# A change to a kernel

A Trainium2 kernel in Tile for eight cores. Each change is traced through the code before it is run; then its result is given, and at the end why.

## The inputs

From the reference program:

~~~python
D_MODEL = 1024
BATCH = 1
SEQ = 512
DEPTH = 1
CHUNK = 64
N_MIXERS = 2
N_GDN_LAYERS = (DEPTH + N_MIXERS - 1) // N_MIXERS
N_SB_LAYERS = DEPTH // N_MIXERS
GDN_HEAD_DIM = 128
GDN_QK_HEADS = D_MODEL // GDN_HEAD_DIM
GDN_V_HEADS = 2 * GDN_QK_HEADS
GDN_KEY_DIM = GDN_QK_HEADS * GDN_HEAD_DIM
GDN_VAL_DIM = GDN_V_HEADS * GDN_HEAD_DIM
GDN_CONV_DIM = 2 * GDN_KEY_DIM + GDN_VAL_DIM
GDN_IN_DIM = GDN_CONV_DIM + GDN_VAL_DIM + 2 * GDN_V_HEADS
CONV_WIDTH = 4
SB_HEAD_DIM = 64
SB_HEADS = D_MODEL // SB_HEAD_DIM
Q_BLOCK = 128
FFN_HIDDEN = -(-(8 * D_MODEL) // (3 * 256)) * 256
EPS = 1e-6
kernel_name = "hybrid_gdn_stickbreaking_trunk"
_drawn_inputs = setup_float32
def setup_float32(seed: int = 0) -> dict:
    key = jax.random.key(0)
    ks = jax.random.split(key, 20)
    nrm = jax.random.normal
    f32 = jnp.float32
    x = nrm(ks[0], (BATCH, SEQ, D_MODEL), f32)
    gdn_w_in = nrm(ks[1], (N_GDN_LAYERS, D_MODEL, GDN_IN_DIM), f32) * D_MODEL ** -0.5
    gdn_conv_w = nrm(ks[2], (N_GDN_LAYERS, GDN_CONV_DIM, CONV_WIDTH), f32) * CONV_WIDTH ** -0.5
    gdn_a_log = jnp.log(jax.random.uniform(ks[3], (N_GDN_LAYERS, GDN_V_HEADS), f32, 1.0, 16.0))
    dt = jnp.exp(jax.random.uniform(ks[4], (N_GDN_LAYERS, GDN_V_HEADS), f32,
                                    math.log(1e-3), math.log(1e-1)))
    gdn_dt_bias = dt + jnp.log(-jnp.expm1(-dt))
    gdn_norm_w = 1.0 + 0.02 * nrm(ks[5], (N_GDN_LAYERS, GDN_HEAD_DIM), f32)
    gdn_w_out = nrm(ks[6], (N_GDN_LAYERS, GDN_VAL_DIM, D_MODEL), f32) * GDN_VAL_DIM ** -0.5
    sb_w_qkv = nrm(ks[7], (N_SB_LAYERS, D_MODEL, 3 * D_MODEL), f32) * D_MODEL ** -0.5
    sb_w_o = nrm(ks[8], (N_SB_LAYERS, D_MODEL, D_MODEL), f32) * D_MODEL ** -0.5
    mix_norm_w = 1.0 + 0.02 * nrm(ks[9], (DEPTH, D_MODEL), f32)
    ffn_norm_w = 1.0 + 0.02 * nrm(ks[10], (DEPTH, D_MODEL), f32)
    ffn_w_gate = nrm(ks[11], (DEPTH, D_MODEL, FFN_HIDDEN), f32) * D_MODEL ** -0.5
    ffn_w_up = nrm(ks[12], (DEPTH, D_MODEL, FFN_HIDDEN), f32) * D_MODEL ** -0.5
    ffn_w_down = nrm(ks[13], (DEPTH, FFN_HIDDEN, D_MODEL), f32) * FFN_HIDDEN ** -0.5
    final_norm_w = 1.0 + 0.02 * nrm(ks[14], (D_MODEL,), f32)
    return {"x": x, "gdn_w_in": gdn_w_in, "gdn_conv_w": gdn_conv_w, "gdn_a_log": gdn_a_log,
            "gdn_dt_bias": gdn_dt_bias, "gdn_norm_w": gdn_norm_w, "gdn_w_out": gdn_w_out,
            "sb_w_qkv": sb_w_qkv, "sb_w_o": sb_w_o, "mix_norm_w": mix_norm_w,
            "ffn_norm_w": ffn_norm_w, "ffn_w_gate": ffn_w_gate, "ffn_w_up": ffn_w_up,
            "ffn_w_down": ffn_w_down, "final_norm_w": final_norm_w}
def setup_float32(seed=0):
    import zlib
    import numpy as np
    out = dict(_drawn_inputs(seed))
    spreads = {}
    factors = {'gdn_norm_w': 4.45, 'mix_norm_w': 2.993, 'ffn_norm_w': 4.415, 'final_norm_w': 2.871}
    for name, (base, spread) in spreads.items():
        noise = np.random.default_rng([zlib.crc32(name.encode()), seed]).standard_normal(out[name].shape)
        drawn = base * np.exp(spread * noise) if base else spread * noise
        out[name] = __import__('jax').numpy.asarray(drawn.astype(out[name].dtype))
    for name, factor in factors.items():
        out[name] = (out[name] * factor).astype(out[name].dtype)
    return out
def setup_inputs():
    return {k: jnp.asarray(v).astype(jnp.bfloat16) for k, v in setup_float32(0).items()}
~~~

## The kernel

This version passes the check below. Parts that the changes do not touch are left out, as marked.

~~~python
import contextlib
from concourse import mybir, masks
import concourse.bass as bass
from concourse.kernels.custom_comms import mesh
from concourse.kernels.custom_comms.operand import DstId, remote_transfer
from concourse.libnrt import PhysicalAddress, get_dma_mask_from_physical, logical_to_physical_core_id
AF = mybir.ActivationFunctionType
ALU = mybir.AluOpType
BF = mybir.dt.bfloat16
F32 = mybir.dt.float32
G8 = [list(range(8))]
EPS = 1e-6
def input_shard_spec():
    return {
        "ffn_w_gate": (None, None, "hbm"),
        "ffn_w_up": (None, None, "hbm"),
        "ffn_w_down": (None, "hbm", None),
    }
def bc(ap, axis, n):
    a = ap.unsqueeze(axis)
    shp = list(a.shape)
    shp[axis] = n
    return a.broadcast_to(shp)
def phys(arm, rank):
    return logical_to_physical_core_id(arm.logical - arm.logical % 8 + rank, arm.node_id_4 & 1, trn_type="TRN2")
def send(cc, arm, rank, pieces):
    to = phys(arm, rank)
    mask = get_dma_mask_from_physical(arm.pa.phys, to)
    pa = PhysicalAddress.from_phys(to)
    for src, dst, sem in pieces:
        cc.remote_dma_fused([remote_transfer(dst_ids=[DstId(rid=pa.rid, pnc=pa.pnc)], dma_engine_mask=mask, remote_sem=sem.sem, src=src, dst=dst)])
def incs_at(arm, rank, senders):
    return sum(get_dma_mask_from_physical(phys(arm, r), phys(arm, rank)).bit_count() for r in senders)
def kernel(tc, ins, outs):
    nc = tc.nc
    V, S, P, T = nc.vector, nc.scalar, nc.gpsimd, nc.tensor
    x = ins["x"][0]
    w_in = ins["gdn_w_in"][0].rearrange("(k p) n -> p k n", p=128)
    with tc.sbuf_pool(name="sb", bufs=1) as sb, tc.psum_pool(name="ps", bufs=8) as pp:
        def tl(shape, dt, name, tag=None):
            if tag:
                return sb.tile(shape, dt, name=name, tag=tag)
            return sb.tile(shape, dt, name=name)
        def bank(name, dt=F32, shape=None, tag="t"):
            return pp.tile(shape or [128, 512], dt, name=name, tag=tag, bufs={"t": 4, "f": 3, "s": 1}[tag])
# ... lines 46 to 83 left out
        G = [(0, 4), (4, 8), (8, 11)]
# ... lines 85 to 90 left out
        def loadd(i, n, tag):
            t = tl([128, n, 1024], BF, f"wd{i}", tag)
            for j in range(n):
                wd[i + j] = t[:, j]
                nc.sync.dma_start(t[:, j], wdr[:, i + j, :])
        HS = [slice(0, 64), slice(64, 128)]
        E = mybir.EngineType
        v42 = lambda t: t.rearrange("p (n h) -> p n h", h=2)
        idb = tl([128, 128], BF, "idb")
# ... lines 100 to 110 left out
        nw = tl([128, 28], F32, "nw")
# ... lines 112 to 120 left out
        def mkdg(eng, g):
            eng.tensor_tensor(dg[:, g], bc(idb[:], 1, 4), bc(cw[:, g, :], 2, 128), ALU.mult)
        def proj(gi, w, tag="f"):
            p = bank("pproj", tag=tag)
            for k in range(8):
                T.matmul(p[:], w[:, k, :], hT[:, k, :], start=(k == 0), stop=(k == 7))
            V.tensor_tensor(pj[:, gi, 3:515], p[:], rb[:], ALU.mult)
        def dummy(n):
            for _ in range(n):
                T.matmul(pwarm[:], warm[:, 0:128], warm[:], start=True, stop=True)
        b16 = tl([128, 128], BF, "b16")
        b32 = tl([128, 128], BF, "b32")
        def blockdiag(b, n):
            nb_ = 128 // n
            P.memset(b[:], 1.0)
            v = b[:].rearrange("p (a f) -> p a f", f=n)
            P.affine_select(out=v, in_=v, compare_op=ALU.is_ge, fill=0.0, base=0, pattern=[[-n, nb_], [0, n]], channel_multiplier=1)
            P.affine_select(out=v, in_=v, compare_op=ALU.is_ge, fill=0.0, base=n - 1, pattern=[[n, nb_], [0, n]], channel_multiplier=-1)
        with tc.manual_schedule(engines={E.PE, E.Activation, E.DVE, E.Pool}):
# ... lines 140 to 144 left out
            V.memset(pj[:, :, 0:3], 0.0)
            masks.make_identity(nc, idb[:])
            P.memset(mhalf[:], -0.5)
            P.memset(Ub[:], 1.0)
# ... lines 149 to 154 left out
            dummy(6)
            pnw = bank("pnw", BF, [128, 28], "f")
            pt = {}
            for hf in range(2):
                for kk in range(2):
                    pt[hf, kk] = bank(f"pt{hf}{kk}", BF, [128, 4, 256])
            def xtr(n):
                for k in range(8):
                    T.transpose(pt[n // 2, k // 4][:, k % 4, (n % 2) * 128 : (n % 2) * 128 + 128], xt[n][:, k * 128 : (k + 1) * 128], idb[:])
            def xsq(n):
                junk = sb.tile([128, 1024], BF, name="junk", bufs=1)
                S.activation(junk[:], xt[n][:], AF.Square, scale=1.0 / 32, accum_out=ssx[:, n : n + 1])
            def xr(a, b):
                P.tensor_scalar(ssx[:, a:b], ssx[:, a:b], EPS, None, ALU.add)
                P.tensor_tensor(rx[:, a:b], ssx[:, a:b], mhalf[:, a:b], ALU.pow)
            def xev(eng, hf, k):
                cs = slice(hf * 256, hf * 256 + 256)
                src = pt[hf, k // 4][:, k % 4, :]
                if eng is S:
                    S.activation(hT[:, k, cs], src, AF.Copy, scale=nw[:, 20 + k : 21 + k])
                else:
                    V.tensor_scalar(hT[:, k, cs], src, nw[:, 20 + k : 21 + k], None, ALU.mult)
            xtr(0)
            T.transpose(pnw[:, 20:28], mxn[:], idb[0:8, 0:8])
            junk0 = tl([128, 1024], BF, "junk0", "QT")
            V.scalar_tensor_tensor(junk0[:], xt[0][:], 1.0 / 1024, xt[0][:], ALU.mult, ALU.mult, accum_out=ssx[:, 0:1])
            V.tensor_copy(nw[:, 20:28], pnw[:, 20:28])
            xtr(1)
            P.tensor_tensor(Lb[:], BDb[:], Ub[:], ALU.subtract)
            P.memset(mi[:], 0.0)
            P.memset(ms[:], 0.0)
            for hs in HS:
                P.affine_select(out=ms[hs], in_=ms[hs], compare_op=ALU.is_gt, fill=-30000.0, base=0, pattern=[[-1, 64]], channel_multiplier=1)
            for k in range(8):
# ... lines 189 to 192 left out
            xsq(2)
            for hs in HS:
                P.affine_select(out=mi[hs], in_=mi[hs], compare_op=ALU.is_ge, fill=-30000.0, base=0, pattern=[[1, 64]], channel_multiplier=-1)
            blockdiag(b16, 16)
# ... lines 197 to 201 left out
            xr(3, 4)
            for hs in HS:
                P.tensor_copy(L64[hs], Lb[hs, hs])
            for k in range(4, 8):
# ... lines 206 to 208 left out
            V.tensor_tensor(rxl[:], rx[:], rxh[:], ALU.subtract)
            for hs in HS:
                P.tensor_copy(U64[hs], Ub[hs, hs])
            P.memset(halfb[:], 0.0)
# ... lines 213 to 219 left out
            P.memset(mplus[:], 0.5)
            for hs in HS:
                P.tensor_copy(m16[hs], b16[hs, hs])
                P.tensor_copy(id64[hs], idb[hs, hs])
                P.tensor_tensor(m32[hs], b32[hs, hs], b16[hs, hs], ALU.subtract)
                P.tensor_tensor(m64[hs], ones[hs, hs], b32[hs, hs], ALU.subtract)
# ... lines 226 to 228 left out
            def kproj(hf, ks):
                cs = slice(hf * 256, hf * 256 + 256)
                for k in ks:
                    T.matmul(pk_[:, cs], wk[:, k, :], hT[:, k, cs], start=(k == 0), stop=(k == 7))
            def baproj(hf):
                for n in (2 * hf, 2 * hf + 1):
                    for k in range(8):
                        T.matmul(pba[:, n, :], hT[:, k, n * 128 : (n + 1) * 128], wba[:, k, :], start=(k == 0), stop=(k == 7))
            def rbmm(ns):
                for n in ns:
                    T.matmul(prb[:, n * 128 : (n + 1) * 128], rxh[:, n : n + 1].broadcast_to([128, 128]), idb[:], start=True, stop=False)
                    T.matmul(prb[:, n * 128 : (n + 1) * 128], rxl[:, n : n + 1].broadcast_to([128, 128]), idb[:], start=False, stop=True)
            kproj(0, range(8))
            baproj(0)
# ... lines 243 to 246 left out
            pEi = bank("pEi", F32, [128, 8, 64])
            T.matmul(pEs[:], idb[:], bc(ms[:], 1, 8), start=True, stop=False)
            T.matmul(pEi[:], idb[:], bc(mi[:], 1, 8), start=True, stop=False)
            u = tl([128, 2, 4, 2], F32, "u")
            V.tensor_tensor(u[:, 0], pba[:, :, 2:4], bc(rx[:], 2, 2), ALU.mult)
            V.scalar_tensor_tensor(u[:, 1], pba[:, :, 0:2], -1.0, bc(rx[:], 2, 2), ALU.mult, ALU.mult)
            V.tensor_tensor(u[:, 0], u[:, 0], bc(dt_b[:], 1, 4), ALU.add)
            uf = u[:].rearrange("p a n h -> p (a n h)")
            ua = tl([128, 16], F32, "ua")
            V.scalar_tensor_tensor(ua[:], uf, -1.0, uf, ALU.mult, ALU.max)
            for hf in range(2):
                cs = slice(hf * 256, hf * 256 + 256)
                S.activation(rb[:, cs], prb[:, cs], AF.Copy)
                V.tensor_tensor(pj[:, 1, 3 + hf * 256 : 259 + hf * 256], pk_[:, cs], rb[:, cs], ALU.mult)
            eA = tl([128, 2], F32, "eA")
# ... lines 262 to 265 left out
            sp = tl([128, 16], F32, "sp")
            V.scalar_tensor_tensor(sp[:], uf, 0.0, ua[:], ALU.max, ALU.add)
            g = tl([128, 8], F32, "g")
            gb = tl([128, 8], BF, "gb")
            gl = tl([128, 8], BF, "gl")
            lb = tl([128, 2, 8], BF, "lb")
            V.scalar_tensor_tensor(v42(gb[:]), v42(sp[:, 0:8]), -1.0, bc(eA[:], 1, 4), ALU.mult, ALU.mult)
            gL = tl([128, 8, 64], BF, "gL", "BT")
            gU = tl([128, 8, 64], BF, "gU", "W2")
            st = tl([128, 7, 8], F32, "st")
# ... lines 276 to 285 left out
            pck = bank("pck")
            kth = tl([128, 512], F32, "kth", "W1")
            kT = tl([128, 512], BF, "kT", "kT")
            sqk = tl([128, 512], BF, "sqk")
            c0, c1 = slice(0, 256), slice(256, 512)
            bv = [bank("pv0"), None]
            def vproj(h, ks):
                for k in ks:
                    T.matmul(bv[h][:], wv[:, k, 128 * h : 128 * h + 128], hT[:, k, :], start=(k == 0), stop=(k == 7))
# ... lines 295 to 299 left out
            for i in range(2):
                T.matmul(pEs[:], idb[:], bc(lb[:, i], 2, 64), start=False, stop=False)
            vproj(0, range(2, 3))
            T.matmul(pEs[:], Ub[:], gL[:], start=False, stop=True)
            vproj(0, range(3, 4))
            ex = tl([128, 7, 8], F32, "ex")
# ... lines 306 to 313 left out
            S.activation(Es[:], pEs[:], AF.Exp)
            V.scalar_tensor_tensor(kT[:, c0], kth[:, c0], 1.0, pck[:, c0], ALU.add, ALU.mult)
            V.scalar_tensor_tensor(kT[:, c1], kth[:, c1], 1.0, pck[:, c1], ALU.add, ALU.mult)
            V.tensor_tensor(sqk[:, c0], kT[:, c0], kT[:, c0], ALU.mult)
            S.activation(sqk[:, c1], kT[:, c1], AF.Square)
            for n in range(4):
                for c in range(2):
                    ks = kT[:, n * 128 + c * 64 : n * 128 + c * 64 + 64]
                    T.matmul(pKK[HS[c], n, :], ks, ks, start=True, stop=True)
            vproj(0, range(4, 5))
            for n in range(4):
                T.matmul(psk[:, n : n + 1], sqk[:, n * 128 : (n + 1) * 128], ones[:, 0:1], start=True, stop=True)
            for i, lh in enumerate((Ub[:], BDb[:], halfb[:, 0, :], halfb[:, 1, :])):
                T.matmul(pst[:, 8 * i : 8 * i + 8], lh, gb[:], start=True, stop=False)
                T.matmul(pst[:, 8 * i : 8 * i + 8], lh, gl[:], start=False, stop=True)
            T.matmul(pEi[:], Lb[:], gU[:], start=False, stop=True)
            pkr = bank("pkr", BF, [128, 4, 128])
            for n in range(4):
                T.transpose(pkr[:, n, :], kT[:, n * 128 : (n + 1) * 128], idb[:])
            vproj(0, range(5, 8))
            bv[1] = None
            Esv = Es[:].rearrange("p (n h) j -> p n h j", h=2)
            V.tensor_scalar(rk2[:], psk[:], -1.0, -4 * EPS, ALU.mult, ALU.add)
            V.reciprocal(rk2[:], rk2[:])
            def mkN(i):
                for n in (2 * i, 2 * i + 1):
                    V.scalar_tensor_tensor(Ns[i][:, 2 * (n % 2) : 2 * (n % 2) + 2, :], bc(pKK[:, n, :], 1, 2), rk2[:, n : n + 1], Esv[:, n], ALU.mult, ALU.mult)
            mkN(0)
            V.tensor_copy(st[:, 0:4, :].rearrange("p a b -> p (a b)"), pst[:, 0:32])
            V.tensor_tensor(st[:, 6], st[:, 0], st[:, 5], ALU.add)
            V.tensor_tensor(st[:, 4], st[:, 1], st[:, 0], ALU.subtract)
            mkN(1)
# ... lines 346 to 348 left out
            nbg = tl([128, 8], BF, "nbg")
            S.activation(kr[:], pkr[:], AF.Copy)
            S.activation(Ei[:].rearrange("p n h j -> p (n h) j"), pEi[:], AF.Exp)
            S.activation(ex[:].rearrange("p a b -> p (a b)"), st[:].rearrange("p a b -> p (a b)"), AF.Exp)
            S.preload_act_table_set("silu_and_others")
            P.tensor_scalar(rk[:], rk2[:], -1.0, None, ALU.mult)
            P.tensor_tensor(rk[:], rk[:], mplus[:], ALU.pow)
            kbn = tl([128, 8, 128], BF, "kbn", "kbn")
            dE = tl([128, 8, 64], BF, "dE")
            def mm(out, lhsT, rhs, start=True, stop=True):
                for m in range(4):
                    for c in range(2):
                        T.matmul(out[HS[c], m, :], lhsT[HS[c], m, :], rhs[HS[c], m, :], start=start, stop=(start or m == 3))
            def pb(name, dt=F32):
                return bank(name, dt, [128, 4, 64])
            D = [dict(N=Ns[i]) for i in range(2)]
            kd = tl([128, 8, 128], BF, "kd", "kd")
            def tstep(name, f, eng, add=None):
                def run():
                    ps_ = []
# ... lines 369 to 372 left out
                    for i in range(2):
                        t = tl([128, 4, 64], BF, f"{name}_{i}")
                        if add == "I":
                            V.tensor_tensor(t[:], ps_[i][:], bc(id64[:], 1, 4), ALU.add)
                        elif add:
                            V.tensor_tensor(t[:], ps_[i][:], D[i][add][:], ALU.add)
                        elif eng[i] == "S":
                            S.activation(t[:], ps_[i][:], AF.Copy)
                        else:
                            V.tensor_copy(t[:], ps_[i][:])
                        D[i][name] = t
                return run
            def first():
                ps_ = []
                for i in range(2):
# ... lines 388 to 390 left out
                    for m in range(4):
                        for c in range(2):
                            T.transpose(pNT[HS[c], m, :], Ns[i][HS[c], m, :], idb[HS[c], HS[c]])
                    for nm in ("N16", "T1", "N16T", "NT", "B32T", "B64T"):
                        d[nm] = tl([128, 4, 64], BF, f"{nm}_{i}")
# ... lines 396 to 399 left out
                V.tensor_copy(exb[:].rearrange("p a b -> p (a b)"), ex[:].rearrange("p a b -> p (a b)"))
                V.tensor_tensor(v42(nbg[:]), v42(ex[:, 6]), bc(rk2[:], 2, 2), ALU.mult)
                P.tensor_tensor(kbn[:].rearrange("p (n h) d -> p n h d", h=2), bc(kr[:], 2, 2), bc(v42(nbg[:]), 3, 128), ALU.mult)
                P.tensor_tensor(dE[:], bc(id64[:], 1, 8), bc(exb[:, 0], 2, 64), ALU.mult)
                for i in range(2):
                    S.activation(D[i]["NT"][:], ps_[i][:], AF.Copy)
                for i in range(2):
                    d = D[i]
                    V.tensor_tensor(d["T1"][:], d["N16"][:], bc(id64[:], 1, 4), ALU.add)
                for i in range(2):
                    P.tensor_tensor(D[i]["B32T"][:], D[i]["NT"][:], bc(m32[:], 1, 4), ALU.mult)
            def pool3():
                for i in range(2):
                    P.tensor_tensor(D[i]["B64T"][:], D[i]["NT"][:], bc(m64[:], 1, 4), ALU.mult)
            def e_q():
                V.tensor_tensor(pj[:, 0, 3:515], bq[0][:], rb[:], ALU.mult)
            bq = []
            def u_q(ks):
                def f():
                    if not bq:
                        bq.append(bank("pq", tag="f"))
                    for k in ks:
                        T.matmul(bq[0][:], wq[:, k, :], hT[:, k, :], start=(k == 0), stop=(k == 7))
                return f
            def e_kd(m):
                S.activation(kd[:, m, :], kr[:, m // 2, :], AF.Copy, scale=ex[:, 4, m : m + 1])
            W1 = tl([128, 8, 128], BF, "W1", "W1")
            W2 = tl([128, 8, 64], BF, "W2", "W2")
            GT = tl([128, 8, 128], BF, "GT", "GT")
            BT = tl([128, 8, 64], BF, "BT", "BT")
            def mmw(p, lhsT, rhs, i, start=True):
                for m in range(4):
                    for c in range(2):
                        T.matmul(p[HS[c], m, :], lhsT[HS[c], m, :], rhs[HS[c], 4 * i + m, :], start=start, stop=(start or m == 3))
            def w1(i):
                p = bank("pW1", F32, [128, 4, 128])
                mmw(p, D[i]["T5"], kd, i)
                S.activation(W1[:, 4 * i : 4 * i + 2, :], p[:, 0:2], AF.Copy)
                V.tensor_copy(W1[:, 4 * i + 2 : 4 * i + 4, :], p[:, 2:4])
            def w2(i):
                p = pb("pW2")
                mmw(p, D[i]["T5"], ATf, i)
                S.activation(W2[:, 4 * i : 4 * i + 4, :], p[:], AF.Copy)
            def gt(i):
                p = bank("pGT", F32, [128, 4, 128])
                mmw(p, D[i]["X2"], W1, i)
                for a in (0, 2):
                    V.tensor_tensor(GT[:, 4 * i + a : 4 * i + a + 2, :], p[:, a : a + 2], W1[:, 4 * i + a : 4 * i + a + 2, :], ALU.add)
            def bt(i):
                p = pb("pBT")
                mmw(p, D[i]["X2"], W2, i)
                V.tensor_tensor(BT[:, 4 * i : 4 * i + 4, :], p[:], W2[:, 4 * i : 4 * i + 4, :], ALU.add)
            crit = [
                first,
                tstep("P2", lambda p, d: mm(p, d["N16T"], d["N16"]), "VS"),
                tstep("P2T", lambda p, d: mm(p, d["N16"], d["N16T"]), "SV"),
                tstep("P4", lambda p, d: mm(p, d["P2T"], d["P2"]), "VS"),
                tstep("P4T", lambda p, d: mm(p, d["P2"], d["P2T"]), "SV"),
                tstep("T2", lambda p, d: mm(p, d["P2T"], d["T1"]), "V", "T1"),
                tstep("P8T", lambda p, d: mm(p, d["P4"], d["P4T"]), "V", "I"),
                tstep("T3", lambda p, d: mm(p, d["P4T"], d["T2"]), "V", "T2"),
                tstep("T4", lambda p, d: mm(p, d["P8T"], d["T3"]), "VS"),
                tstep("T4T", lambda p, d: mm(p, d["T3"], d["P8T"]), "SV"),
                tstep("X", lambda p, d: mm(p, d["B32T"], d["T4"]), "VS"),
                tstep("T5", lambda p, d: mm(p, d["T4T"], d["X"]), "V", "T4"),
                tstep("X2", lambda p, d: mm(p, d["B64T"], d["T5"]), "VS"),
            ]
            qT = tl([128, 512], BF, "qT", "qT")
            qr = tl([128, 4, 128], BF, "qr")
            AT = tl([128, 4, 2, 64], BF, "AT")
            ATf = AT[:].rearrange("p n h j -> p (n h) j")
            sqq = tl([128, 512], BF, "sqq")
            s2 = tl([128, 4], F32, "s2")
            vsc = tl([128, 8], BF, "vsc")
            vh = tl([128, 4, 2, 128], BF, "vh", "vh")
            vb = tl([128, 8, 128], BF, "vb", "vb")
            sz = tl([128, 4, 256], BF, "sz", "sz")
            B = {}
            def u_qconv():
                B["pcq"] = p = bank("pcq", tag="f")
                for j in range(4):
                    T.matmul(p[:], dg[:, 0, j, :], pj[:, 0, j : j + 512], start=(j == 0), stop=(j == 3))
            def e_qconv():
                S.activation(qT[:], B["pcq"][:], AF.Silu)
                P.tensor_tensor(sqq[:], qT[:], qT[:], ALU.mult)
            def u_qk():
                B["pQK"] = p = bank("pQK", F32, [128, 4, 64], "f")
                for n in range(4):
                    for c in range(2):
                        cs = slice(n * 128 + c * 64, n * 128 + c * 64 + 64)
                        T.matmul(p[HS[c], n, :], kT[:, cs], qT[:, cs], start=True, stop=True)
                B["pqr"] = p = bank("pqr", BF, [128, 4, 128], "f")
                for n in range(4):
                    T.transpose(p[:, n, :], qT[:, n * 128 : (n + 1) * 128], idb[:])
            qk_s = tl([128, 4, 64], BF, "qk_s")
            def e_qk():
                S.activation(qk_s[:], B["pQK"][:], AF.Copy)
                S.activation(qr[:], B["pqr"][:], AF.Copy)
                V.tensor_tensor(AT[:], bc(qk_s[:], 2, 2), Ei[:], ALU.mult)
            def u_psq():
                for n in range(4):
                    T.matmul(psm[:, 128 + n : 129 + n], sqq[:, n * 128 : (n + 1) * 128], ones[:, 0:1], start=True, stop=True)
            def e_psq():
                V.tensor_scalar(s2[:], psm[:, 128:132], EPS, 128.0 * EPS, ALU.add, ALU.mult)
            def e_v0():
                V.tensor_tensor(pj[:, 2, 3:515], bv[0][:], rb[:], ALU.mult)
            def e_v1():
                V.tensor_tensor(pj[:, 3, 3:515], bv[1][:], rb[:], ALU.mult)
            def u_v1(ks):
                def f():
                    if bv[1] is None:
                        bv[1] = bank("pv1", tag="f")
                    vproj(1, ks)
                return f
            def u_vconv(half):
                def f():
                    B["pvc", half] = p = bank("pvc", F32, [128, 2, 2, 128], "f")
                    for h in range(2):
                        for n2 in range(2):
                            n = half * 2 + n2
                            for j in range(4):
                                T.matmul(p[:, n2, h, :], pj[:, 2 + h, n * 128 + j : n * 128 + j + 128], dg[:, 2 + h, j, :], start=(j == 0), stop=(j == 3))
                return f
            def e_vconv(half):
                if half == 0:
                    V.tensor_tensor(v42(vsc[:]), v42(ex[:, 5]), bc(rk[:], 2, 2), ALU.mult)
                S.activation(vh[:, half * 2 : half * 2 + 2], B["pvc", half][:], AF.Silu)
                ms_ = slice(4 * half, 4 * half + 4)
                P.tensor_tensor(vb[:, ms_], vh[:, half * 2 : half * 2 + 2].rearrange("p n h d -> p (n h) d"), bc(vsc[:, ms_], 2, 128), ALU.mult)
            def u_z(n, part):
                def f():
                    if part == 0:
                        B["pz", n] = bank("pz", F32, [128, 256], "f")
                    for k in range(4 * part, 4 * part + 4):
                        T.matmul(B["pz", n][:], hT[:, k, n * 128 : (n + 1) * 128], wz[:, k, :], start=(k == 0), stop=(k == 7))
                return f
            def e_za(n):
                S.activation(sz[:, n, :], B["pz", n][:], AF.Silu, scale=rx[:, n : n + 1])
            nop = lambda: None
            def u_nw():
                pnw = B["pnw"] = bank("pnw2", BF, [128, 28], "f")
                T.transpose(pnw[:, 0:17], nrm[:], idb[0:17, 0:17])
            def seq(*fs):
                def f():
                    for g_ in fs:
                        g_()
                return f
            kds = lambda *ms_: (lambda: [e_kd(m) for m in ms_])
            fill = [
                (u_v1(range(0, 3)), e_v0),
                (u_v1(range(3, 6)), nop),
                (seq(u_v1(range(6, 8)), u_q(range(0, 1))), seq(e_v1, pool3)),
                (u_q(range(1, 4)), nop),
                (u_q(range(4, 8)), seq(e_q, kds(0, 1))),
                (u_vconv(0), nop),
                (nop, seq(lambda: e_vconv(0), kds(2, 3))),
                (u_vconv(1), nop),
                (u_qconv, seq(e_qconv, lambda: e_vconv(1), kds(4))),
                (u_z(0, 0), nop),
                (u_qk, kds(5, 6)),
                (u_z(0, 1), seq(e_qk, kds(7))),
                (nop, nop),
            ]
            pend = nop
            for c_, (uu, ee) in zip(crit, fill):
                c_()
                pend()
                uu()
                pend = ee
            pend()
            for i in range(4):
                loadd(i, 1, f"xt{i}")
            QT = tl([128, 2, 8, 64], BF, "QT", "QT")
            MT = tl([128, 2, 8, 128], BF, "MT", "MT")
            def op_M(i):
                p = [bank("pMT", F32, [128, 4, 128]) for _ in range(2)]
                for m in range(4):
                    for c in range(2):
                        T.matmul(p[c][:, m, :], kbn[HS[c], 4 * i + m, :], GT[HS[c], 4 * i + m, :], start=True, stop=True)
                for c in ((1, 0) if i == 0 else (0, 1)):
                    o_ = MT[:, c, 4 * i : 4 * i + 4, :]
                    if c:
                        V.tensor_copy(o_, p[c][:])
                    else:
                        S.activation(o_, p[c][:], AF.Copy)
            def op_Q(i):
                p = [bank("pQT", F32, [128, 4, 64], "f") for _ in range(2)]
                for m in range(4):
                    mm_ = 4 * i + m
                    for c in range(2):
                        T.matmul(p[c][:, m, :], qr[HS[c], mm_ // 2, :], dE[HS[c], mm_, :], start=True, stop=False)
                    for c in range(2):
                        T.matmul(p[c][:, m, :], kbn[HS[c], mm_, :], BT[HS[c], mm_, :], start=False, stop=True)
                for c in (1, 0):
                    S.activation(QT[:, c, 4 * i : 4 * i + 4, :], p[c][:], AF.Copy)
            Ss = [None, None]
            hist = []
            og = tl([128, 8, 128], BF, "og", "og")
            oT = tl([128, 2, 512], BF, "oT", "oT")
            oss = tl([128, 8], F32, "oss")
            orr = tl([128, 8], F32, "orr")
            GV = {}
            def op_GV(ch):
                if ch > 6:
                    return
                n, c = ch // 2, ch % 2
                GV[ch] = p = bank("pGV", F32, [128, 2, 128])
                for h in range(2):
                    T.matmul(p[:, h, :], GT[HS[c], 2 * n + h, :], vb[HS[c], 2 * n + h, :], start=(h == 0), stop=(ch == 0 and h == 1))
            def chain(ch):
                n, c = ch // 2, ch % 2
                hist.append(list(Ss))
                if ch == 7:
                    return
                p = GV[ch]
                if ch > 0:
                    for h in range(2):
                        T.matmul(p[:, h, :], MT[:, c, 2 * n + h, :], Ss[h][:], start=False, stop=(h == 1))
                for h in range(2):
                    m = 2 * n + h
                    Sn = sb.tile([128, 128], BF, name=f"S{h}_{ch}")
                    if ch > 0:
                        V.scalar_tensor_tensor(Sn[:], Ss[h][:], ex[:, 2 + c, m : m + 1], p[:, h, :], ALU.mult, ALU.add)
                    else:
                        V.tensor_copy(Sn[:], p[:, h, :])
                    Ss[h] = Sn
                if ch >= 1:
                    op_GV(ch + 2)
            def outmm(n):
                B["po", n] = po = bank("po", F32, [128, 2, 128], "f" if n < 1 else "t")
                for h in range(2):
                    for c in range(2):
                        T.matmul(po[HS[c], h, :], BT[HS[c], 2 * n + h, :], vb[HS[c], 2 * n + h, :], start=(h == 0), stop=(n == 0 and c == 0 and h == 1))
                for c in range(2):
                    if n == 0 and c == 0:
                        continue
                    for h in range(2):
                        T.matmul(po[HS[c], h, :], QT[:, c, 2 * n + h, :], hist[2 * n + c][h][:], start=False, stop=(h == 1))
            def outa(n):
                po = B["po", n]
                for h in range(2):
                    m = 2 * n + h
                    jk = sb.tile([128, 128], BF, name="jk", bufs=2)
                    S.activation(jk[:], po[:, h, :], AF.Square, scale=128.0**-0.5, accum_out=oss[:, m : m + 1])
                ms2 = slice(2 * n, 2 * n + 2)
                V.tensor_scalar(orr[:, ms2], oss[:, ms2], s2[:, n : n + 1], None, ALU.add)
                P.tensor_tensor(orr[:, ms2], orr[:, ms2], mhalf[:, 0:2], ALU.pow)
            def outb(n):
                po = B["po", n]
                for h in range(2):
                    m = 2 * n + h
                    V.scalar_tensor_tensor(og[:, m, :], po[:, h, :], orr[:, m : m + 1], sz[:, n, h * 128 : h * 128 + 128], ALU.mult, ALU.mult)
            def outc(n):
                p = bank("poT", BF, [128, 2, 128])
                for h in range(2):
                    T.transpose(p[:, h, :], og[:, 2 * n + h, :], idb[:])
                S.activation(oT[:, :, n * 128 : (n + 1) * 128], p[:], AF.Copy, scale=nw[:, 16:17])
            z = lambda n, part: u_z(n, part)()
            def dummy2(n):
                for _ in range(n):
                    T.matmul(B["pw2"][:], warm[:, 0:128], warm[:], start=True, stop=True)
            w1(0)
            w1(1)
            w2(0)
            e_za(0)
            w2(1)
            gt(0)
            z(1, 0)
            u_psq()
            bt(0)
            op_GV(0)
            op_GV(1)
            op_M(0)
            chain(0)
            e_psq()
            gt(1)
            z(1, 1)
            chain(1)
            e_za(1)
            bt(1)
            u_nw()
            V.tensor_copy(nw[:, 0:17], B["pnw"][:, 0:17])
            op_GV(2)
            z(2, 0)
            chain(2)
            op_M(1)
            z(2, 1)
            e_za(2)
            chain(3)
            op_Q(0)
            chain(4)
            outmm(0)
            outa(0)
            op_Q(1)
            chain(5)
            outmm(1)
            outa(1)
            z(3, 0)
            chain(6)
            z(3, 1)
            e_za(3)
            outmm(2)
            outb(0)
            outa(2)
            chain(7)
            outmm(3)
            B["pw2"] = bank("pwarm2", tag="f")
            dummy2(2)
            outb(1)
            outa(3)
            outc(0)
            outc(1)
            outb(2)
            dummy2(1)
            outc(2)
            outb(3)
            outc(3)
            dummy2(7)
            yOt = tl([128, 8, 512], BF, "yO", "wz")
            yO = [yOt[:, 0:4], yOt[:, 4:8]]
            rO = tl([128, 8], F32, "rO")
            P.memset(yOt[:, 0:4], 0.0)
            V.memset(yOt[:, 4:8], 0.0)
            P.memset(rO[:], 0.0)
            S.preload_act_table_set("sqrt_and_others")
        oA = tl([128, 8, 2, 64], BF, "oA")
        mesh.tile_mesh_alltoall_device(tc, oA[:], oT[:], "R p h (S t) -> S p R h t", replica_groups=G8)
        loadd(10, 1, "oT")
        for i, tg_ in enumerate(("wv", "dg", "pj")):
            loadd(4 + 2 * i, 2, tg_)
        epsb = tl([128, 1], F32, "epsb")
        P.memset(epsb[:], EPS)
        with tc.manual_schedule(engines={E.PE, E.Activation, E.DVE}):
            pxo = bank("pxo", BF, [128, 8, 64], "f")
            for k in range(8):
                T.transpose(pxo[:, k, :], xo[:, k * 128 : (k + 1) * 128], idb[0:64, 0:64])
            xoT = tl([128, 8, 64], BF, "xoT")
            S.activation(xoT[:], pxo[:], AF.Copy)
            x1 = tl([128, 8, 64], F32, "x1")
            x2 = tl([128, 8, 64], F32, "x2")
            sqx = tl([128, 8, 64], BF, "sqx")
            sqy = tl([128, 8, 64], BF, "sqy")
            rP = tl([128, 2, 64], F32, "rP")
            h2 = [tl([128, 2, 2, 64], BF, f"h2_{j}") for j in range(4)]
            pn = bank("pn", F32, [128, 64], "s")
            def normmm(j):
                for c in (2 * j, 2 * j + 1):
                    T.matmul(pn[:], ones[:], sqx[:, c, :], start=(c == 0), stop=(c == 7))
            for j in range(4):
                js = slice(2 * j, 2 * j + 2)
                px1 = bank("px1", F32, [128, 2, 64])
                for c in range(2):
                    cc_ = 2 * j + c
                    for r in range(8):
                        for h in range(2):
                            T.matmul(px1[:, c, :], wo[:, 2 * r + h, cc_ * 128 : (cc_ + 1) * 128], oA[:, r, h, :], start=(r == 0 and h == 0), stop=(r == 7 and h == 1))
                if j:
                    normmm(j - 1)
                V.tensor_tensor(x1[:, js], px1[:], xoT[:, js], ALU.add)
                V.tensor_tensor(h2[j][:, 0], x1[:, js], bc(nw[:, 2 * j : 2 * j + 2], 2, 64), ALU.mult)
                S.activation(sqx[:, js], x1[:, js], AF.Square)
        yA = [tl([128, 2, 64], BF, f"yA_{j}", ("vh", "vb", "sz", "rb")[j]) for j in range(4)]
# ... lines 762 to 767 left out
        act = [tl([128, b - a, 128], BF, f"act{i}", ("kT", "qT", "Es")[i]) for i, (a, b) in enumerate(G)]
        yb = [tl([128, 2, 2, 64], BF, f"yb_{j}", ("kd", "kbn", "QT", "GT")[j]) for j in range(4)]
        rbf = tl([128, 128], BF, "rbf")
        with tc.manual_schedule(engines={E.PE, E.Activation, E.DVE}):
            pgu = {}
            for gi in range(3):
                for kind in "gu":
                    pgu[gi, kind] = bank("pgu", F32, [128, 4, 128], "t" if gi < 2 else "f")
            def gmm(gi, kind, ks):
                lo, hi = G[gi]
                w = (wg if kind == "g" else wu)[gi]
                for a in range(hi - lo):
                    for k in ks:
                        T.matmul(pgu[gi, kind][:, a, :].rearrange("p (r t) -> p r t", t=64), w[:, k, a * 128 : a * 128 + 128], h2[k // 2][:, :, k % 2, :], start=(k == 0 and a == 0), stop=(k == 7 and a == hi - lo - 1))
# ... lines 782 to 793 left out
        with tc.manual_schedule(engines={E.PE, E.Activation, E.DVE}):
# ... lines 795 to 797 left out
            def gate(gi):
                n = G[gi][1] - G[gi][0]
                gmm(gi, "g", range(2, 8))
                tg = tl([128, 4, 128], F32, "tg", "MT")
                sg = sb.tile([128, 4, 128], BF, name="sg", bufs=1)
                srs[gi] = sb.tile([128, 4, 128], BF, name="sr", bufs=2)
                V.tensor_tensor(tg[:, 0:n], pgu[gi, "g"][:, 0:n], bc(rPf, 1, n), ALU.mult)
                S.activation(sg[:, 0:n], tg[:, 0:n], AF.Silu)
                V.tensor_tensor(srs[gi][:, 0:n], sg[:, 0:n], bc(rbf[:], 1, n), ALU.mult)
            def up(gi):
                n = G[gi][1] - G[gi][0]
                gmm(gi, "u", range(2, 8))
                V.tensor_tensor(act[gi][:], pgu[gi, "u"][:, 0:n], srs[gi][:, 0:n], ALU.mult)
# ... lines 811 to 818 left out
            def down(j, gs, half=(0, 1)):
                if j not in py:
                    py[j] = bank("py", F32, [128, 2, 128])
                for c in half:
                    cs = slice((2 * j + c) * 128, (2 * j + c) * 128 + 128)
                    for gi in gs:
                        for i in range(*G[gi]):
                            T.matmul(py[j][:, c, :], wd[i][:, cs], act[gi][:, i - G[gi][0], :], start=(i == 0 and c == 0), stop=(i == 10 and c == 1))
            def dev(j):
                if j % 2 == 0:
                    V.tensor_copy(yb[j][:].rearrange("p s c t -> p c s t"), py[j][:].rearrange("p c (s t) -> p c s t", t=64))
                else:
                    S.activation(yb[j][:].rearrange("p s c t -> p c s t"), py[j][:].rearrange("p c (s t) -> p c s t", t=64), AF.Copy)
            def xadd(j):
                V.tensor_tensor(x1[:, 2 * j : 2 * j + 2], yb[j][:, 0], x1[:, 2 * j : 2 * j + 2], ALU.add)
            down(0, (0, 1))
            down(0, (2,))
# ... lines 836 to 840 left out
        def y_sends(arm, js):
            send(cc, arm, arm.logical % 8 ^ 1, [(yb[j][:, 1], yA[j][:], cc.sems[5 + j]) for j in js])
        def y_waits(js):
            for j in js:
                cc.wait_inc(cc.sems[5 + j], 16, acquire=[yA[j][:]])
        def g_sends(arm, js):
            me = arm.logical % 8
            send(cc, arm, 0, [(yo[j % 2][HS[j // 2]], yO[me // 4][HS[j // 2], me % 4, 256 * (j % 2) : 256 * (j % 2) + 256], cc.sems[9]) for j in js])
        yo = [tl([128, 256], BF, f"yo_{j}") for j in range(2)]
        y2 = tl([128, 8, 64], BF, "y2")
        rc = tl([128, 1], F32, "rc")
        pf_ = {}
        def ysum(j):
            js = slice(2 * j, 2 * j + 2)
            V.tensor_tensor(x2[:, js], yA[j][:], x1[:, js], ALU.add)
            S.activation(sqy[:, js], x2[:, js], AF.Square)
            V.tensor_tensor(y2[:, js], x2[:, js], bc(nw[:, 8 + 2 * j : 10 + 2 * j], 2, 64), ALU.mult)
        def ynorm(j):
            for c in (2 * j, 2 * j + 1):
                for a in range(2):
                    T.matmul(pnc[HS[a], :], sqy[:, c, :], ones[:, 0:1], start=(c == 0), stop=(c == 7))
        def ytr(j):
            if j % 2 not in pf_:
                pf_[j % 2] = bank(f"pfin{j % 2}", BF, [128, 2, 128], "t")
            for c in (2 * j, 2 * j + 1):
                T.transpose(pf_[j % 2][HS[j // 2], c % 2, :], y2[:, c, :], idb[:])
        def yev(j, dve):
            hs = HS[j // 2]
            ev = pf_[j % 2][hs].rearrange("p a b -> p (a b)")
            if dve:
                V.tensor_copy(yo[j % 2][hs], ev)
            else:
                S.activation(yo[j % 2][hs], ev, AF.Copy)
        for arm in tc.SwitchCoreId([E.Pool], n=256):
            y_sends(arm, (0, 1))
# ... lines 876 to 885 left out
        with tc.manual_schedule(engines={E.PE, E.Activation, E.DVE}):
# ... lines 887 to 889 left out
            ytr(0)
            yev(0, False)
            ynorm(1)
            ytr(1)
            yev(1, True)
            down(3, (0, 1, 2), (1,))
            dev(3)
# ... lines 897 to 899 left out
            ytr(2)
            yev(2, False)
        for arm in tc.SwitchCoreId([E.Pool], n=256):
            g_sends(arm, (0, 1))
            y_sends(arm, (3,))
        y_waits((3,))
        with tc.manual_schedule(engines={E.PE, E.Activation, E.DVE}):
# ... lines 907 to 909 left out
            S.activation(rc[:], pnc[:], AF.Sqrt, scale=1.0 / 1024, bias=epsb[:, 0:1])
            yev(3, True)
            V.reciprocal(rc[:], rc[:])
        for arm in tc.SwitchCoreId([E.Pool], n=256):
# ... lines 914 to 920 left out
        for lo, hi in ((0, 3), (3, 8)):
            for q in range(lo, hi):
                sl = yO[q // 4][:, q % 4]
                if q == 2:
                    nc.scalar.activation(sl, sl, AF.Copy, scale=rO[:, q : q + 1])
                else:
                    nc.vector.tensor_scalar(sl, sl, rO[:, q : q + 1], None, ALU.mult)
            nc.sync.dma_start(ov[0][:, lo:hi], yOt[0:64, lo:hi])
            nc.scalar.dma_start(ov[1][:, lo:hi], yOt[64:128, lo:hi])
~~~

## The check

Each version is built for the chip and then run in the instruction-level simulator with its race detector on. The run must end, and the outputs must be finite and agree with the reference within bounds. A version can fail by a data race, a semaphore race, a deadlock, NaN or inf, wrong values, a read of memory that it has not written, or a refusal by the build. The simulator fills memory that was never written with NaN and refuses most reads of bytes that still belong to an earlier tile. Tile gives a tile its slot at its first write; tiles of one tag take their slots in the order in which the code first writes them, while other ready work may be reordered; a deadlock over slots is found when the kernel is built. The race detector takes semaphore waits and drains, with what follows from them, as order. Queue order serves between TensorE's matmuls and transposes, except in the row-tile case below; on another engine it does not order a compute instruction's write after an earlier compute instruction's read, whatever the distance. It also counts as data races, when nothing orders them, two engines on one PSUM bank and 32-partition quadrant, reads included; two matmuls from different row tiles of one tiling mode into one bank and quadrant; and two Pool instructions in which different Q7 cores both read or both write the same 16 partitions, the cores being counted from each operand's start partition. A wait on an engine's compute instruction covers its earlier compute instructions. Most reads of SBUF or PSUM bytes last written under another tensor's name are refused, padding included.

## Change 1, to the kernel above

~~~diff
--- before.py
+++ after.py
@@ -442,9 +442,10 @@
                 S.activation(W2[:, 4 * i : 4 * i + 4, :], p[:], AF.Copy)
             def gt(i):
                 p = bank("pGT", F32, [128, 4, 128])
-                mmw(p, D[i]["X2"], W1, i)
-                for a in (0, 2):
-                    V.tensor_tensor(GT[:, 4 * i + a : 4 * i + a + 2, :], p[:, a : a + 2], W1[:, 4 * i + a : 4 * i + a + 2, :], ALU.add)
+                T.matmul(p[:], idb[:], W1[:, 4 * i : 4 * i + 4, :], start=True, stop=False)
+                mmw(p, D[i]["X2"], W1, i, start=False)
+                S.activation(GT[:, 4 * i : 4 * i + 2, :], p[:, 0:2], AF.Copy)
+                V.tensor_copy(GT[:, 4 * i + 2 : 4 * i + 4, :], p[:, 2:4])
             def bt(i):
                 p = pb("pBT")
                 mmw(p, D[i]["X2"], W2, i)
@@ -547,17 +548,17 @@
             kds = lambda *ms_: (lambda: [e_kd(m) for m in ms_])
             fill = [
                 (u_v1(range(0, 3)), e_v0),
-                (u_v1(range(3, 6)), nop),
+                (u_v1(range(3, 6)), kds(0, 1)),
                 (seq(u_v1(range(6, 8)), u_q(range(0, 1))), seq(e_v1, pool3)),
-                (u_q(range(1, 4)), nop),
-                (u_q(range(4, 8)), seq(e_q, kds(0, 1))),
+                (u_q(range(1, 4)), kds(2, 3)),
+                (u_q(range(4, 8)), seq(e_q, kds(4, 5))),
                 (u_vconv(0), nop),
-                (nop, seq(lambda: e_vconv(0), kds(2, 3))),
-                (u_vconv(1), nop),
-                (u_qconv, seq(e_qconv, lambda: e_vconv(1), kds(4))),
+                (nop, seq(lambda: e_vconv(0), kds(6, 7))),
+                (u_vconv(1), lambda: e_vconv(1)),
+                (u_qconv, e_qconv),
                 (u_z(0, 0), nop),
-                (u_qk, kds(5, 6)),
-                (u_z(0, 1), seq(e_qk, kds(7))),
+                (u_qk, e_qk),
+                (u_z(0, 1), nop),
                 (nop, nop),
             ]
             pend = nop
@@ -572,26 +573,19 @@
             QT = tl([128, 2, 8, 64], BF, "QT", "QT")
             MT = tl([128, 2, 8, 128], BF, "MT", "MT")
             def op_M(i):
-                p = [bank("pMT", F32, [128, 4, 128]) for _ in range(2)]
-                for m in range(4):
-                    for c in range(2):
-                        T.matmul(p[c][:, m, :], kbn[HS[c], 4 * i + m, :], GT[HS[c], 4 * i + m, :], start=True, stop=True)
                 for c in ((1, 0) if i == 0 else (0, 1)):
-                    o_ = MT[:, c, 4 * i : 4 * i + 4, :]
-                    if c:
-                        V.tensor_copy(o_, p[c][:])
-                    else:
-                        S.activation(o_, p[c][:], AF.Copy)
+                    p = bank("pMT", F32, [128, 4, 128])
+                    for m in range(4):
+                        T.matmul(p[:, m, :], kbn[HS[c], 4 * i + m, :], GT[HS[c], 4 * i + m, :], start=True, stop=True)
+                    S.activation(MT[:, c, 4 * i : 4 * i + 4, :], p[:], AF.Copy)
             def op_Q(i):
-                p = [bank("pQT", F32, [128, 4, 64], "f") for _ in range(2)]
+                p = bank("pQT", F32, [128, 2, 4, 64], "f")
                 for m in range(4):
                     mm_ = 4 * i + m
                     for c in range(2):
-                        T.matmul(p[c][:, m, :], qr[HS[c], mm_ // 2, :], dE[HS[c], mm_, :], start=True, stop=False)
-                    for c in range(2):
-                        T.matmul(p[c][:, m, :], kbn[HS[c], mm_, :], BT[HS[c], mm_, :], start=False, stop=True)
-                for c in (1, 0):
-                    S.activation(QT[:, c, 4 * i : 4 * i + 4, :], p[c][:], AF.Copy)
+                        T.matmul(p[:, c, m, :], qr[HS[c], mm_ // 2, :], dE[HS[c], mm_, :], start=True, stop=False)
+                        T.matmul(p[:, c, m, :], kbn[HS[c], mm_, :], BT[HS[c], mm_, :], start=False, stop=True)
+                S.activation(QT[:, :, 4 * i : 4 * i + 4, :], p[:], AF.Copy)
             Ss = [None, None]
             hist = []
             og = tl([128, 8, 128], BF, "og", "og")
@@ -661,52 +655,52 @@
             w1(0)
             w1(1)
             w2(0)
+            z(1, 0)
+            gt(0)
+            w2(1)
+            gt(1)
             e_za(0)
-            w2(1)
-            gt(0)
-            z(1, 0)
-            u_psq()
-            bt(0)
             op_GV(0)
+            op_M(0)
             op_GV(1)
-            op_M(0)
             chain(0)
-            e_psq()
-            gt(1)
             z(1, 1)
+            op_GV(2)
             chain(1)
             e_za(1)
-            bt(1)
-            u_nw()
-            V.tensor_copy(nw[:, 0:17], B["pnw"][:, 0:17])
-            op_GV(2)
+            bt(0)
             z(2, 0)
             chain(2)
             op_M(1)
+            u_psq()
+            e_psq()
+            u_nw()
+            V.tensor_copy(nw[:, 0:17], B["pnw"][:, 0:17])
+            chain(3)
             z(2, 1)
+            bt(1)
+            chain(4)
             e_za(2)
-            chain(3)
             op_Q(0)
-            chain(4)
+            z(3, 0)
+            chain(5)
             outmm(0)
+            op_Q(1)
             outa(0)
-            op_Q(1)
-            chain(5)
-            outmm(1)
-            outa(1)
-            z(3, 0)
             chain(6)
             z(3, 1)
             e_za(3)
+            outmm(1)
+            outa(1)
+            outb(0)
             outmm(2)
-            outb(0)
             outa(2)
             chain(7)
             outmm(3)
             B["pw2"] = bank("pwarm2", tag="f")
             dummy2(2)
+            outa(3)
             outb(1)
-            outa(3)
             outc(0)
             outc(1)
             outb(2)
~~~

### Trace

1. Hunks in order.
- `gt`: the add of W1 moves from VectorE to an identity matmul into `pGT` (tag "t"). `mmw` runs with `start=False`, and the evacuation is split between ScalarE and VectorE.
- `fill`: the times of `e_kd`, `e_vconv(1)` and `e_qk` change. Buffers written are `kd`, `vh`, `vb`, `qk_s`, `AT`, `qr`.
- `op_M`: one `pMT` bank per c, filled and drained in turn, all drained by ScalarE.
- `op_Q`: two `pQT` banks become one `[128, 2, 4, 64]` bank (tag "f"), drained by one activation.
- Tail list: `gt(1)`, `bt`, `op_M`, `u_psq`, `u_nw`, `z`, `outmm` and `outa`/`outb` are reordered.

2. `gt`, accumulation. `T.matmul(p[:], idb[:], W1[...], start=True, stop=False)` has K=128, M=128 and 4*128=512 fp32 columns, which is exactly one 2 KiB bank. Both operands are bf16 in SBUF. It clears and then sets the written-bits over all four quadrants. `mmw(..., start=False)` then adds at m=0..3 for c=0,1, with `stop` true only at m=3. No later `start=True` falls in the bank before the drain, so every element is W1 plus X2-product, as before.

3. `gt`, row tiles. Do the two c values collide? The output is `p[HS[c], m, :]` with operands at `HS[c]`: row tile 0 writes partitions 0-63 and row tile 64 writes 64-127, which are different quadrants. The identity matmul has another tiling mode, so the row-tile rule as stated does not pair it with these. Closed by `p[HS[c], m, :]`.

4. `gt`, drain. ScalarE reads `p[:, 0:2]` and VectorE reads `p[:, 2:4]` of one bank. Tile serializes two engines on one bank of one tensor, so no overlap arises. GT slices 4i..4i+1 and 4i+2..4i+3 are together complete.

5. `fill`. Indices given to `kds` are (0,1), (2,3), (4,5), (6,7): all eight, each once. `kr` and `ex` are written before `crit` starts, and `w1` reads `kd` after the loop. `e_vconv(1)` is now pending from entry 7 and runs in trip 8, after `u_vconv(1)`. `e_qk` from entry 10 runs in trip 11, before `w2` reads `ATf`. Tag "f" at its fullest is trip 10, with `pz` 0, `pQK` and `pqr`: three slots of three, since `e_qconv` read `pcq` in trip 9. Partly left out: `first`, `tstep`; their use of "t" banks is not altered by the diff.

6. `op_M`. Each bank holds products of one c only: `kbn[HS[c], ...]` and `GT[HS[c], ...]`, K=64, M=128, four m. Different row tiles therefore lie in different banks. For i=0 the order is c=1 then 0; both MT halves are written. `chain(1)` reads `MT[:, 1, 0..1]`, written by then.

7. `op_Q`, shape. `[128, 2, 4, 64]` fp32 is 512 words per partition, one bank. Flags at m=0: c=0 opens with `start=True` and is closed by the `kbn` matmul before c=1 opens. The start of c=1 clears the written-bits of the whole bank, but c=0 is finished there and its data stay. Values would come out right, provided the writes happen one after another.

8. `op_Q`, row tiles. Do the c=0 and c=1 matmuls share a bank and quadrant? `qr[HS[c], mm_ // 2, :]` has 64 rows and 128 columns, so its output fills all 128 partitions. With c=0 the operands start at partition 0 (row tile 0); with c=1 at partition 64 (row tile 64). Both are 64-row by 128-column mode. Output for m=0: c=0 writes columns 0-63 and c=1 writes columns 256-319 of the same bank, on all four quadrants. Trips continue so to m=3, with columns 192-255 and 448-511.

9. Does anything order those two streams? The `kbn` matmul of c=0 is followed directly in the queue by the `qr` matmul of c=1; no other engine's result lies between. The Trainium skill, on PSUM, says that different row tiles may not access one bank at the same time, that software must order them, and that disjoint columns are no protection: two such writes into one bank and quadrant raise the collision error. TensorE queue order is not an order across row tiles, and Tile gives two TensorE instructions queue order only. The replaced code kept `p[c]` in separate banks, which removed the pairing. The suspicion stands: `p[:, c, m, :]` is a PSUM conflict, in both `op_Q(0)` and `op_Q(1)`.

10. Tail, tag "t". After `chain(2)`, GV[3] and GV[4] are live; `op_M(1)` needs a bank at a time, with one or two of the four free. Later, `po` 1, 2, 3 take three and `poT` the fourth, after GV[6] was read in `chain(6)`. No cycle shows.

11. Tail, tag "f". Around `op_Q(1)`, `pz` 3, `po` 0 and `pQT` make three. `e_za(3)` and `outb(0)` free theirs before `pwarm2`. It fits.

12. Tail, reads. `gt(1)` precedes `chain(2)`, whose `op_GV(4)` reads GT 4,5. `bt(0)` precedes `op_Q(0)`, and `bt(1)` precedes `op_Q(1)` and `outmm(2)`. `e_psq` precedes `outa(0)`. `outmm(1)` wants `hist[2]` and `hist[3]`, appended by `chain(3)`. `outb(n)` follows `e_za(n)` and `outa(n)` each time. `nw[:, 16:17]` is written before `outc(0)`. No unwritten read appears.

13. Weighing. One fault is found: the merged `pQT` bank takes matmuls from row tiles 0 and 64 of one mode into the same quadrants, with nothing ordering them. It does not depend on the schedule, since the pairs are adjacent in program order on TensorE. No build refusal or deadlock was found that would come earlier, and the numbers would otherwise agree. The forecast is a data race reported at `op_Q(0)`.

Verdict before the run: it fails with a data race (chance of passing: 4 in 100).

### Result

The version failed with a data race.

~~~text
concourse.bass_interp.WorkerRaceCondition: Worker process crashed during simulation: 1 (exit code 1), 2 (exit code 1), 3 (exit code 1), 4 (exit code 1), 5 (exit code 1), 6 (exit code 1), 7 (exit code 1), 8 (exit code 1)
Worker 1 raised bass_rust.PsumBankConflict: PSUM bank conflict (core 0): PE WRITE(pQT_1127) and the earlier PE WRITE(pQT_1127) both use PSUM bank 3, partitions 0-31, and nothing orders them: the earlier instruction is PE instruction #1102 and engine PE is only synchronized with PE instructions through #1062. PSUM collision: two Tensor Engine matmuls from different row tiles (stationary operands at SBUF partitions 0 and 64, tiling mode 64x128) write the same PSUM bank quadrant (partitions 0-127 and 0-127) without ordering. The PE array runs different row tiles of one tiling mode concurrently; o [cut]
Prior Instruction I-1129 :  PE Matmult out=[dt.float32@pQT_1127_set:[[512, 128], [1, 64]]] in=[dt.bfloat16@BT_503_set:[[512, 64], [1, 64]], dt.bfloat16@kbn_497_set:[[1024, 64], [1, 128]]] start_tensor_calc=False stop_tensor_calc=True tile_size=(64, 128) tile_position=(0, 0) ldweights=False  layer=timed_kernel
Current Instruction I-1130 :  PE Matmult out=[dt.float32@pQT_1127_set+256:[[512, 128], [1, 64]]] in=[dt.bfloat16@dE_498_set+32768:[[512, 64], [1, 64]], dt.bfloat16@qr_505_set+32768:[[512, 64], [1, 128]]] start_tensor_calc=True stop_tensor_calc=False tile_size=(64, 128) tile_position=(64, 0) ldweights=False  layer=timed_kernel
Prior Instruction Traceback:
File "kernel.py", line 684, in kernel
op_Q(0)
File "kernel.py", line 587, in op_Q
T.matmul(p[:, c, m, :], kbn[HS[c], mm_, :], BT[HS[c], mm_, :], start=False, stop=True)
~~~

## Trying a fix

Steps 8 and 9 found this. In `pQT_1127`, bank 3, the prior I-1129 is the `kbn` matmul at tile (0, 0); current I-1130 is the `qr` matmul at (64, 0), output +256. PE instruction #1102 is ordered only through #1062. The message's tail is cut.

~~~diff
--- before.py
+++ after.py
@@ -580,11 +580,11 @@
                     S.activation(MT[:, c, 4 * i : 4 * i + 4, :], p[:], AF.Copy)
             def op_Q(i):
-                p = bank("pQT", F32, [128, 2, 4, 64], "f")
-                for m in range(4):
-                    mm_ = 4 * i + m
-                    for c in range(2):
-                        T.matmul(p[:, c, m, :], qr[HS[c], mm_ // 2, :], dE[HS[c], mm_, :], start=True, stop=False)
-                        T.matmul(p[:, c, m, :], kbn[HS[c], mm_, :], BT[HS[c], mm_, :], start=False, stop=True)
-                S.activation(QT[:, :, 4 * i : 4 * i + 4, :], p[:], AF.Copy)
+                for c in (1, 0):
+                    p = bank("pQT", F32, [128, 4, 64], "f")
+                    for m in range(4):
+                        mm_ = 4 * i + m
+                        T.matmul(p[:, m, :], qr[HS[c], mm_ // 2, :], dE[HS[c], mm_, :], start=True, stop=False)
+                        T.matmul(p[:, m, :], kbn[HS[c], mm_, :], BT[HS[c], mm_, :], start=False, stop=True)
+                    S.activation(QT[:, c, 4 * i : 4 * i + 4, :], p[:], AF.Copy)
             Ss = [None, None]
             hist = []
~~~

Each `pQT` tile now takes one row tile only, and a reused slot waits for the ScalarE drain. At `op_Q(1)`, `pz` 3 and `po` 0 hold two of three "f" slots, so the second `pQT` can take the first one's slot after its drain; two at once would not fit. That drain depends on no later TensorE work, so no deadlock is expected. Some risk remains in the reordered tail, which has not yet run past `op_Q(0)`. Chance of passing: 88 in 100.

The patched version passed the check.

One sentence before the patch needs correcting: in the message it is engine PE that is synchronized only through PE instruction #1062, and the prior matmul, #1102, lies beyond that point and so is not ordered. The pass confirms that one row tile per `pQT` bank removes the conflict and that the reordered tail runs to its end in the simulator; the version was not run on a chip. The patch cures the fault. It gives up the merged bank and its single activation: each `op_Q` drains twice, and in `op_Q(1)`, with one "f" slot free, the second half waits for the first half's drain.

## Why change 1 failed

The Trainium skill's PSUM page gives the rule: different row tiles of one tiling mode may not write one bank and quadrant at the same time, and software must order them. Before the change, `p[c]` kept the two row tiles in separate banks. A chip could report the collision too: the page measured error 1004 at four or more fp32 columns per matmul, and these have 64.

The trace in hindsight. The forecast was right, and steps 8 and 9 decided it: they foresaw the very pair of matmuls that the message prints.

The first run stopped inside `op_Q(0)`, so its simulation said nothing of what follows; its build had already found no deadlock over slots. The patched version, which keeps the rest of the change and its tail order, settles steps 4, 6, 10 and 12 for the simulator. Step 11's bank count was made for the merged `pQT`. It still fits, because the patched form needs one such bank at a time. Step 5 leaned partly on the left-out parts of `first` and `tstep`, and said so.

To carry over. When a change merges PSUM tiles into one bank, check whether matmuls of one tiling mode write it from different row tiles (operands starting at partitions 0 and 64 here) into the same quadrants with no synchronization between them; disjoint columns and TensorE program order do not protect them.
